# A change to a kernel

A Trainium2 kernel in raw Bass. Each change is traced through the code before it is run; then its result is given, and at the end why.

## The inputs

From the reference program:

~~~python
D_MODEL = 1024
BATCH = 1
SEQ = 512
DEPTH = 1
CHUNK = 64
HEAD_DIM = 64
N_HEADS_FOX = 8
N_HEADS_CHUNK = 8
WIDTH_FOX = N_HEADS_FOX * HEAD_DIM
WIDTH_CHUNK = N_HEADS_CHUNK * HEAD_DIM
LEFT_CHUNKS = 8
BAND_CHUNKS = LEFT_CHUNKS + 1
REL_CLIP = 128
Q_BLOCK = 128
D_FF = 2816
CONV_WIDTH = 3
LN_EPS = 1e-5
N_MOD = 6
PROJ_SIZES = (WIDTH_FOX, WIDTH_FOX, WIDTH_FOX, N_HEADS_FOX,
              WIDTH_CHUNK, WIDTH_CHUNK, WIDTH_CHUNK, D_MODEL, D_MODEL)
PROJ_COLS = sum(PROJ_SIZES)
DEPTH_2 = 2
N_MIXERS = 2
N_META = 16
N_HEADS = 16
QK_NOPE_DIM = 64
QK_ROPE_DIM = 32
QK_HEAD_DIM = QK_NOPE_DIM + QK_ROPE_DIM
V_HEAD_DIM = 64
Q_LORA_RANK = 384
KV_LORA_RANK = 256
ROPE_THETA = 10000.0
POOL_WINDOWS = (2, 4, 8, 16)
N_POOL_GROUPS = len(POOL_WINDOWS)
POOL_GROUP_DIM = D_MODEL // N_POOL_GROUPS
NORM_EPS = 1e-6
N_MLA_LAYERS = len(range(0, DEPTH_2, N_MIXERS))
N_POOL_LAYERS = DEPTH_2 - N_MLA_LAYERS
_drawn_inputs = setup_inputs
def setup_inputs(seed=0):
    out = dict(first_inputs(seed))
    for name, value in second_inputs(seed + 1).items():
        if name != "x":
            out[name + "_2"] = value
    return out
def setup_inputs(seed=0):
    import zlib
    import numpy as np
    out = dict(_drawn_inputs(seed))
    spreads = {}
    factors = {'rel_bias': 2.98, 'conv_b': 5.038, 'b_ada': 2.886, 'ffn_conv_b_2': 5.217}
    for name, (base, spread) in spreads.items():
        noise = np.random.default_rng([zlib.crc32(name.encode()), seed]).standard_normal(out[name].shape)
        drawn = base * np.exp(spread * noise) if base else spread * noise
        out[name] = __import__('jax').numpy.asarray(drawn.astype(out[name].dtype))
    for name, factor in factors.items():
        out[name] = (out[name] * factor).astype(out[name].dtype)
    return out
~~~

## The kernel

This version passes the check below. Parts that the changes do not touch are left out, as marked.

~~~python
from contextlib import ExitStack
import concourse.bass as bass
from concourse import mybir
P = 128
D = 1024
KD = D // P
S1 = 512
META = 16
S2 = S1 + META
H1 = 8
H2 = 16
FF = 2816
# ... lines 13 to 30 left out
STAGES = [
    ("qk", 4, 4), ("forget", 1, 1), ("v", 4, 2), ("merge", 12, 2), ("out", 4, 2),
    ("up_a", 4, 11), ("down_a", 12, 2),
    ("dqkv", 6, 1), ("uq", 4, 2), ("uk", 2, 1), ("uv", 2, 1), ("wo", 4, 2),
# ... lines 35 to 43 left out
BATCH = {
# ... lines 45 to 48 left out
    "uv": [(5, 0, 0), (5, 1, 3)], "wo": [(4, 3, 0)],
# ... lines 50 to 54 left out
TAILS = {"wo": (1, 4), "down_b": (1, 4), "pool": (0, 8), "down_c": (1, 4)}
# ... lines 56 to 59 left out
TAIL_N = {name: j for j, name in enumerate(TAILS)}
TAIL0 = {name: sum(n for _, n in list(TAILS.values())[:j]) for name, j in TAIL_N.items()}
def tiles_in(name, k, before=None):
    return sum(1 for n, _, p in BATCH[name][:before] for j in range(n) if (p + j) % 4 == k)
for _name, _b, _t in STAGES:
    FULL0[_name], FREE0[_name] = _f, list(_u)
    _f += sum(n - 1 for n, _, _ in BATCH[_name]) * (1 if _name in NORMS1 else TAILS.get(_name, (_t,))[0])
# ... lines 67 to 86 left out
COL2 = 512 - HALF2
HALVES = ((0, HALF2), (HALF2, S2))
FIRST = {"up_c": META - 2, "down_c": META}
POOL_LOWERS = (2, 3, 4, 5)
POOL_TILES = (((0, META), (META, P), (META + P, P)), ((HALF2, P), (HALF2 + P, P)))
BAND = P + 16
VEC, _v = {}, 0
for _name, _w in [("c", 8), ("b_ada", 48), ("ln1_g", 8), ("ln1_b", 8), ("ln2_g", 8), ("ln2_b", 8),
                  ("b_f", 1), ("qk_scale", 4), ("rel_far", 8), ("sel", 8),
                  ("mix_pre", 16), ("mix_post", 16), ("ffn_pre", 16), ("ffn_post", 16),
                  ("q_norm", 3), ("kv_norm", 2), ("pool_scale", 8), ("eps", 2),
                  ("cnt", 64), ("conv", 3 * 4 * 2 * KF)]:
    VEC[_name] = _v
    _v += _w
NVEC = _v
SET_UP = 14
# ... lines 103 to 108 stand in the diff
        def sb(name, cols, dt=F32):
            return ctx.enter_context(nc.sbuf_tensor(name, [P, cols], dt))
        def region(*tensors):
            with ExitStack() as over:
                return [over.enter_context(nc.sbuf_tensor(n, [P, c], dt)) for n, c, dt in tensors]
        def sem(name):
            return ctx.enter_context(nc.semaphore(name))
        X = sb("X", KD * S2)
        w_raw = sb("w_raw", RING * BLK)
        w_hi = sb("w_hi", RING * BLK, F32R)
        w_lo = sb("w_lo", RING * BLK, F32R)
        work = sb("work", 4 * S2)
        RS = sb("RS", S2)
        vec = sb("vec", NVEC)
        mod = sb("mod", 48)
# ... lines 124 to 136 left out
        (m_out,) = region(("m_out", KD * S2, F32))
# ... lines 138 to 174 left out
        PS = ctx.enter_context(nc.psum_tensor("PS", [P, 4, 2 * 512], F32))
# ... lines 176 to 230 left out
        ln2_ok, r02_ok, rs2_ok = halves("ln2_ok"), halves("r02_ok"), halves("rs2_ok")
        wm_ok, xh_ok, sqx_ok = halves("wm_ok"), halves("xh_ok"), halves("sqx_ok")
        th_ok, hi_ok, hh_ok = halves("th_ok"), halves("hi_ok"), halves("hh_ok")
# ... lines 234 to 239 left out
        def x1(k):
            return X[:, k * S2 + META:(k + 1) * S2]
        def ht(t, k, n=S1):
            return t[:, k * S2:k * S2 + n]
        def half(s, name=None):
            return max(HALVES[s][0], FIRST.get(name, 0)), HALVES[s][1]
        def hf(t, k, s, name=None):
            a, b = half(s, name)
            return t[:, k * S2 + a:k * S2 + b]
        def psum_half(k, s, name=None):
            a, b = half(s, name)
            return PS[:, k, COL2 + a:COL2 + b]
# ... lines 252 to 293 left out
        def wait_y1(eng, name, s, k):
            if k < 4:
                wait_out(eng, name, 0, k, 0)
            elif s == 0:
# ... lines 298 to 306 left out
        def z_tile(i, m=None):
            return z_all[:, i * D:(i + 1) * D] if m is None else z_all[:, i * D + m * P:i * D + (m + 1) * P]
# ... lines 309 to 318 left out
        def sums_at(s, c):
            return X_SUMS if (s, c) == (0, 2 * TAIL_N["pool"] + 2) else (c + 1) % 2
        def pool_ps(m, s):
            a, b = HALVES[s]
# ... lines 323 to 331 left out
        def v1(name, i):
            c = VEC[name]
            if isinstance(i, int):
                return vec[:, c + i:c + i + 1]
            return vec[:, ds(i + c, 1)]
# ... lines 337 to 341 left out
        def psum2(k):
            return PS[:, k, COL2:COL2 + S2]
# ... lines 344 to 355 left out
        def wait_half(eng, name, s, i):
# ... lines 357 to 359 left out
            elif name == "pool":
                eng.wait_ge(tail_ok[1], 6 + i + 1)
            elif m < 3:
                eng.wait_ge(tail_ok[1], {"wo": 0, "down_b": 3, "down_c": 14}[name] + m + 1)
            else:
                eng.wait_ge(w_used, BLK0[name] + 2 * NB[name] + RING)
        def wait_half_out(eng, name, s, i):
            if s == 0:
                eng.wait_ge(mo_a, TAIL0[name] + i + 1)
            else:
                bi, g = (i // 4, 0) if name == "pool" else (0, 1)
                wait_out(eng, name, bi, i % 4, g)
        def out_sem(name, bi, i):
            return free[(BATCH[name][bi][2] + i) % 4]
        class Chain:
            def __init__(self, eng, s):
                self.eng, self.s, self.base, self.k, self.g, self.per = eng, s, 0, 0, None, 0
# ... lines 377 to 379 left out
            def wait(self, back=0):
                n = self.base + self.k - back
                self.eng.wait_ge(self.s, n if self.g is None else self.g * self.per + n)
            def turn(self, g, per):
                self.base, self.k, self.g, self.per = self.base + self.k, 0, g, per
            def end(self, turns):
                assert self.k == self.per, (self.k, self.per)
                self.base, self.k, self.g = self.base + turns * self.per, 0, None
# ... lines 388 to 419 left out
        def o_psum2(par, late, sums=None):
            a, b = ((0, 256), (256, S2))[late]
            r = slice(0, P) if sums is None else slice(64 * (par ^ sums), 64 * (par ^ sums) + 64)
# ... lines 423 to 426 left out
        inv2, half2, twice2 = RS, ht(work, 2, S2), ht(work, 3, S2)
# ... lines 428 to 445 left out
        def rel_part1(t, p, par=None):
            o = (p % 2) * 512 + (par or 0) * 256
            return t[:, o:o + (512 if par is None else 256)]
# ... lines 449 to 462 left out
        def o_psum1(par=None):
            if par is not None:
# ... lines 465 to 470 left out
        def o_turned1(i=None):
            return PS[:, 3, S1:2 * S1] if i is None else PS[:, 3, S1 + i * QB:S1 + (i + 1) * QB]
# ... lines 473 to 477 left out
        def _(sp):
            for k in range(KD):
                sp.dma_start(X[:, k * S2 + META:(k + 1) * S2], xT[k]).then_inc(x_in[k], 16)
            def load_w(n, slot, at=None):
                if at is None:
                    at = n if n > BLK0["forget"] else (n + 1) % (BLK0["forget"] + 1)
                sp.wait_ge(w_lo_ok, n + 1)
                sp.dma_start(w_raw[:, slot * BLK:(slot + 1) * BLK],
                             stream[ds(at, 1)].rearrange("a p c -> p (a c)")).then_inc(w_in[slot], 16)
            def load_ada(n, slot):
                if isinstance(n, int) and n < KD:
                    pass
                elif isinstance(n, int) and n < 2 * KD:
# ... lines 491 to 494 left out
                elif isinstance(n, int) and n < 3 * KD:
# ... lines 496 to 509 left out
            sp.dma_start(X[:, :].rearrange("p (k t) -> p k t", k=KD)[:, :, 0:META],
# ... lines 511 to 538 left out
            for s in range(2):
                a, b = max(META, HALVES[s][0]), HALVES[s][1]
                for k in (0, 1, 5, 2, 3, 6, 4, 7) if s else range(KD):
                    if s and k >= LAST_DVE:
                        sp.wait_ge(pieces_ok, (3, 5, 6)[k - LAST_DVE])
                    else:
                        sp.wait_ge(xh_ok[s], TAIL_N["down_c"] * KD + k + 1)
                    sp.dma_start(yT[k][:, a - META:b - META], X[:, k * S2 + a:k * S2 + b]).then_inc(out_done, 16)
            sp.wait_ge(out_done, 2 * 16 * KD)
        @block.tensor
        def _(pe):
# ... lines 550 to 552 left out
            def spans(T, name=None):
                return [(0, S1, 0)] if T == S1 else [(*half(s, name), COL2) for s in range(2)]
# ... lines 555 to 567 left out
            def batch(name, bi, g, n, blocks, tiles, kks, cols, x, T, h_ready=None, between=None, place=None,
                      between_at=0):
                done = 0
                for bi_, b in enumerate(blocks):
# ... lines 572 to 574 left out
                    for m in range(tiles):
                        if bi_ == 0:
                            begin(name, bi, m, g)
                            if place is not None:
# ... lines 579 to 692 left out
            def attention2():
# ... lines 694 to 731 left out
                def outputs_early(p, par):
                    if p == 0 and par == 0:
                        pe.wait_ge(free[3], FREE0["wo"][3] + 1)
# ... lines 735 to 847 left out
            def half_block(name, b, s, rows, k0, x, start, stop, begin_tile=None, told=0, teller=None, h_wait=None,
# ... lines 849 to 853 left out
                for m in range(4):
                    if begin_tile is not None:
                        begin_tile(m)
                    for k in range(rows):
                        if m == 0 and h_wait is not None:
# ... lines 859 to 888 left out
            def last_pair(name, s, k0, x, h_wait, cuts=None):
                h_w, l_w, at = [], [], []
# ... lines 891 to 943 left out
            def tail1(name, x, rows, ready):
# ... lines 945 to 961 left out
                r0 = done
# ... lines 963 to 986 left out
            def head1(name, before, x, cuts=None):
                l = NORMS1[before]
                def beside(b, m):
# ... lines 990 to 993 left out
                    elif b == 1 and m == 3:
                        sums_squares(before, 1, 0, KD)
                    elif b == 2 and m == 2:
                        spread(before, 1, 2)
                    elif b == 3 and m == 0:
                        spread(before, 1, 3 if before == "out" else 4)
                    elif b == 3 and m == 1 and before == "out":
                        spread(before, 1, 4)
                for s in range(2):
# ... lines 1003 to 1008 left out
                    cut = None if cuts is None else [cuts[s]]
# ... lines 1010 to 1019 left out
                    if s:
                        last_pair(name, s, 4, x, h_wait, None if cuts is None else [cuts[s]])
            def bank_free(name, slot, s):
                wait_half_out(pe, name, s, TAILS[name][1] - 4 + slot)
            def sum_squares(name, s):
                j, n = TAIL_N[name], TAILS[name][1]
                bank_free(name, 0, s)
                if n == 4:
                    pe.wait_ge(sum4_ok, (1, 2, None, 3)[j])
                    pe.matmul(psum_half(0, s, name), ones[:, :], hf(RS, 0, s, name), start=True, stop=False)
                for m in range(n):
                    pe.wait_ge(sqm_ok[s], TAIL0[name] + m + 1)
                    last = pe.matmul(psum_half(0, s, name), ones[:, :], hf(work if n == 4 else sqx, m, s, name),
                                     start=n == 8 and m == 0, stop=m == n - 1)
                last.then_inc(sum_ok[s], 1)
            def sum_square(name, s, m):
                if m == 0:
                    bank_free(name, 0, s)
                    pe.wait_ge(sum4_ok, (1, 2, None, 3)[TAIL_N[name]])
                    pe.matmul(psum_half(0, s, name), ones[:, :], hf(RS, 0, s, name), start=True, stop=False)
                pe.wait_ge(sqm_ok[s], TAIL0[name] + m + 1)
                last = pe.matmul(psum_half(0, s, name), ones[:, :], hf(work, m, s, name), start=False, stop=m == 3)
                if m == 3:
                    last.then_inc(sum_ok[s], 1)
            def last_tiles(name, x, rows):
                nb = NB[name]
                n0 = BLK0[name] + nb
                for m in range(4):
                    for b in (nb - 2, nb - 1):
                        slot, k0 = (n0 + b) % RING, sum(rows[:b])
                        for k in range(rows[b]):
                            xh, xl = x(k0 + k)
                            last = mm3(PS[:, m, :], wtile(w_hi, slot, k, m), wtile(w_lo, slot, k, m), xh, xl,
                                       [(*half(1, name), COL2)], False, b == nb - 1 and k == rows[b] - 1)
# ... lines 1054 to 1060 left out
            def sum_x_squares(name, s, tiles=range(KD)):
                for k in tiles:
                    if k == 0:
                        bank_free(name, 1, s)
                    pe.wait_ge(sqx_ok[s], TAIL_N[name] * KD + k + 1)
                    last = pe.matmul(psum_half(1, s), ones[:, :], hf(sqx, k, s), start=k == 0, stop=k == KD - 1)
                if k == KD - 1:
                    last.then_inc(sum_ok[s], 1)
            def tail(name, x, rows):
                nb = NB[name]
                n0 = BLK0[name] + nb
                r0 = sum(rows[:nb - 4])
                def beside(b, m):
# ... lines 1074 to 1076 left out
                    if name == "wo" and (b, m) in ks:
# ... lines 1078 to 1092 left out
                for s in range(2):
                    done = r0
# ... lines 1095 to 1124 left out
            def pool_rows(i, k):
# ... lines 1126 to 1128 left out
                last = pe.matmul(PS[0:tn, z, o:o + 256], X[:, k * S2 + t0:k * S2 + t0 + tn], pool_w[:, w:w + 256],
# ... lines 1130 to 1132 left out
                elif i < 4 and k == KD - 1:
                    last.then_inc(zt_ok, 1)
            def pool_norm(s, k):
                pe.wait_ge(sqx_ok[s], TAIL_N["down_b"] * KD + k + 1)
# ... lines 1137 to 1142 left out
            def pool_tiles0():
                for k in range(KD):
                    if k % 4 == 0:
                        pe.wait_ge(w_hi_ok, BLK0["pool"] + k // 4 + 1)
                    pe.wait_ge(xh_ok[0], TAIL_N["down_b"] * KD + k + 1)
                    for i in (1, 2):
                        if k == 0:
                            bank_free("down_b", z_psum(i), 0)
                        elif k == 4:
# ... lines 1152 to 1163 left out
            def pool_tile1(i):
                z_out(pe, i - 2)
                for k in range(KD):
                    pe.wait_ge(xh_ok[1], TAIL_N["down_b"] * KD + k + 1)
                    pool_rows(i, k)
            def pool_x_squares(tiles):
                for k in tiles:
                    if k == 0:
                        pe.wait_ge(mo_a, TAIL0["pool"] + 8)
                    pe.wait_ge(sqx_ok[0], TAIL_N["pool"] * KD + k + 1)
                    last = pe.matmul(psum_half(X_SUMS, 0), ones[:, :], hf(sqx, k, 0), start=k == 0, stop=k == KD - 1)
                    if k == KD - 1:
                        last.then_inc(sum_ok[0], 1)
            def pool_square(s, m):
                pe.wait_ge(sqm_ok[s], TAIL0["pool"] + m + 1)
                last = pe.matmul(psum_half(0, s), ones[:, :], hf(sqx, m, s), start=m == 0, stop=m == 7)
                if m == 7:
                    last.then_inc(sum_ok[s], 1)
            def pool_half(s):
# ... lines 1183 to 1185 left out
                for m in range(8):
                    if s == 0 and m >= 2:
                        pe.wait_ge(mo_a, TAIL0["pool"] + m - 2 + 1)
                    elif s and m == 2:
                        pe.wait_ge(mo_a, TAIL0["pool"] + 8)
                    elif s and m >= 3:
# ... lines 1192 to 1211 left out
                    elif s:
# ... lines 1213 to 1226 left out
            pe.matmul(PS[:, 0, 512:512 + KD * META], ones[:, :], RS[:, 0:KD * META], start=True, stop=True)\
# ... lines 1228 to 1285 left out
            for k in range(3):
                pe.wait_ge(free[k], FREE0["wo"][k] + 1)
# ... lines 1288 to 1298 left out
            batch("wo", 0, 0, BLK0["wo"], range(4), 4, 2, 4, ox2, S2, (o_lo, 0), None, wo_place)
            tail("wo", ox2, (2,) * 4)
            sum_squares("wo", 1)
            head("up_b", "wo", 0, 0)
            head("up_b", "wo", 1, 0)
# ... lines 1304 to 1316 left out
        def _(gp):
# ... lines 1318 to 1435 left out
            lower_blocks(BLK0["uk"], BLK0["wo"])
            gp.wait_ge(w_lo_ok, BLK0["wo"] + RING)
# ... lines 1438 to 1443 left out
            lower_blocks(BLK0["wo"], BLK0["wo"] + 2)
            gp.wait_ge(w_lo_ok, BLK0["wo"] + 2 + RING)
            lower_qk2(0, 0)
            lower_qk2(0, 1)
            lower_blocks(BLK0["wo"] + 2, BLK0["wo"] + 4)
            lower_qk2(1, 0)
            lower_qk2(1, 1)
            with gp.Fori(1, H2 // 2 - 1) as p:
                finish_o2(p - 1, 0)
                lower_qk2(p + 1, 0)
                finish_o2(p - 1, 1)
                lower_qk2(p + 1, 1)
                lower_o2(p - 1)
            for p in (H2 // 2 - 2, H2 // 2 - 1):
                finish_o2(p, 0)
                finish_o2(p, 1)
                lower_o2(p)
            def lower_one(name, b):
# ... lines 1462 to 1468 stand in the diff
            lower_blocks(BLK0["wo"] + RING, BLK0["up_b"])
            lower_ahead("up_b")
            add_x("wo", 1)
            lower_blocks(BLK0["up_b"] + RING, BLK0["pool"])
            gp.wait_ge(w_lo_ok, BLK0["pool"] + RING)
            gp.wait_ge(w_hi_ok, BLK0["pool"] + 2)
            gp.sem_inc(w_lo_ok, 2)
            lower_pieces("up_c", 0, 4)
            add_x("pool", 1)
            lower_blocks(BLK0["up_c"] + 4, NBLK)
            def over_root(k):
                m = hf(m_out, k, 1, "down_c")
                gp.tensor_tensor(m, m, hf(RS, 0, 1, "down_c"), ALU.mult).then_inc(pieces_ok, 1)
            def add_last(k, n):
                gp.wait_ge(pieces_ok, n)
                x = hf(X, k, 1, "down_c")
                gp.tensor_tensor(x, x, hf(m_out, k, 1, "down_c"), ALU.add).then_inc(pieces_ok, 1)
            gp.wait_ge(rs2_ok[1], 7)
# ... lines 1487 to 1493 left out
        def _(act_):
# ... lines 1495 to 1515 left out
            def stage(name, g=0, take=None, done=0):
                b = RING + done
                for bi, (_, end, _) in enumerate(BATCH[name]):
# ... lines 1519 to 1521 left out
                    if take is not None:
# ... lines 1523 to 1526 left out
            def loop(name, turns, take=None, per=0):
                with act_.Fori(0, turns) as g:
                    chain.turn(g, per)
                    stage(name, g, None if take is None else lambda bi: take(g, bi))
# ... lines 1531 to 1546 left out
            def deviation(n, T, eps, bank=0, t=None):
                ln, r0 = t if t is not None else (ht(work, 2, T), ht(work, 3, T))
                act_.wait_ge(n_sq_used, cnt_["sq"])
                cnt_["ln"] += 1
                act_.activation(ln, psumT(bank, T), ACT.Ln, bias=v1("eps", eps), scale=1.0 / (n * P)).then_inc(n_ln, 1)
                act_.wait_ge(n_ln, cnt_["ln"])
                act_.activation(r0, ln, ACT.Exp, scale=-0.5).then_inc(n_r0, 1)
            def take_first(name):
# ... lines 1555 to 1557 left out
                def take(_):
                    for m in range(4):
                        wait_tile(act_, name, 0, m)
                        tile = full_row(m_out, m, name)
                        copy(tile, PS[:, m, COL2 + FIRST.get(name, 0):COL2 + S2]).then_inc(out_sem(name, 0, m), 1)
# ... lines 1563 to 1579 left out
            def take_half(name, s, tiles=range(4)):
                if s == 0:
                    act_.wait_ge(sum4_ok, cnt_["four"])
                for i in tiles:
                    wait_half(act_, name, s, i)
                    act_.activation(hf(work, i, s, name), psum_half(i, s, name), ACT.Square).then_inc(sqm_ok[s], 1)
                    gain = v1("ffn_post", KD + 4 + i) if s and name == "down_c" and 4 + i >= LAST_DVE else 1.0
                    copy(hf(m_out, i + 4, s, name), psum_half(i, s, name), gain).then_inc(free[i] if s else mo_a, 1)
            def root(s, c, name=None):
                act_.wait_ge(sum_ok[s], c)
                act_.activation(hf(work, 2, s, name), psum_half(sums_at(s, c), s, name), ACT.Ln, bias=v1("eps", 1),
                                scale=1.0 / D).then_inc(ln2_ok[s], 1)
                act_.wait_ge(ln2_ok[s], c)
                act_.activation(hf(work, 3, s, name), hf(work, 2, s, name), ACT.Exp, scale=-0.5)\
                    .then_inc(r02_ok[s], 1)
            def square_x(name, s, tiles=range(KD)):
                for k in tiles:
                    act_.wait_ge(xh_ok[s], TAIL_N[name] * KD + k + 1)
                    act_.activation(hf(sqx, k, s), hf(X, k, s), ACT.Square).then_inc(sqx_ok[s], 1)
            def round_h(s, base, k):
                act_.wait_ge(th_ok[s], base + k + 1)
                copy(hf(H_hi, k, s), hf(work, k % 2, s)).then_inc(hi_ok[s], 1)
            def grow_pool(b):
# ... lines 1603 to 1606 left out
                for kk in range(4):
                    w = w_raw[:, slot * BLK + kk * 256:slot * BLK + (kk + 1) * 256]
                    ins = copy(pool_w[:, (4 * b + kk) * 256:(4 * b + kk + 1) * 256], w, v1("mix_pre", KD + 4 * b + kk))
# ... lines 1610 to 1617 left out
            def root_pool(s):
                act_.wait_ge(sum_ok[s], 4)
                act_.activation(zcol(s, 1), zstat(s), ACT.Ln, bias=v1("eps", 1), scale=1.0 / D).then_inc(ln2_ok[s], 1)
                act_.wait_ge(ln2_ok[s], 4)
                act_.activation(zcol(s, 2), zcol(s, 1), ACT.Exp, scale=-0.5).then_inc(r02_ok[s], 1)
            def take_z(i):
                s, tn = (0, POOL_TILES[0][i][1]) if i < 3 else (1, POOL_TILES[1][i - 3][1])
                act_.wait_ge(rs2_ok[s], 4)
# ... lines 1626 to 1629 left out
            def square_out(s, m):
                wait_half(act_, "pool", s, m)
                act_.activation(hf(sqx, m, s), pool_ps(m, s), ACT.Square, scale=v1("pool_scale", m))\
                    .then_inc(sqm_ok[s], 1)
            def take_out(m):
                copy(hf(m_out, m, 1), pool_ps(m, 1), v1("pool_scale", m)).then_inc(free[m % 4], 1)
            def split(n, T, hi, scale=None, shift=None):
                for k in range(n):
                    cnt_["t"] += 1
                    act_.wait_ge(t_ok, cnt_["t"])
                    if scale is not None:
# ... lines 1641 to 1736 left out
            def ffn(up, down, T, layer, mid0, behind_first=None, behind_up=None):
                a = FIRST.get(down, 0)
                def take(g, u, behind_taps=None):
                    act_.wait_ge(midl_ok, g * 2 + (mid0 + 1))
                    for m in range(4):
                        wait_tile(act_, up, 0, m, g)
                        c = layer * 8 * KF + 4 * m
                        act_.activation(ht(work, m, T)[:, a:], u(m)[:, a:], ACT.Identity,
                                        bias=v1("conv", g * 16 + (c + 3)), scale=v1("conv", g * 16 + (c + 2)))\
                            .then_inc(y_ok, 1)
                    if behind_taps is not None:
# ... lines 1748 to 1775 left out
            def squares1(l, s, ks=range(KD)):
                for k in ks:
                    act_.wait_ge(c1_ok, tile1(l, s, k))
                    act_.activation(h1(sqx, k, s), h1(X, k, s), ACT.Square).then_inc(sq1_ok, 1)
            def root1(l, s, second):
# ... lines 1781 to 1784 left out
                else:
                    act_.activation(col1(s, 4), stat1(s, 4), ACT.Ln, bias=v1("eps", 0), scale=1.0 / D)\
                        .then_inc(stat1_ok[s], 1)
                act_.wait_ge(stat1_ok[s], n + 1)
                ln, r0 = (12, 13) if second else (4, 5)
                act_.activation(col1(s, r0), col1(s, ln), ACT.Exp, scale=-0.5).then_inc(stat1_ok[s], 1)
            def take_row1(l, s, i):
                act_.wait_ge(row1_ok, value1(l, s, i))
                to = {2: h1(RS, 0, s), 3: gate[:, s * HALF1:(s + 1) * HALF1], 4: h1(work, 3, s)}[i]
                copy(to, spread1(i, s)).then_inc(rc1_ok, 1)
            def affine1(s, k):
                act_.wait_ge(z1_ok, tile1(1, s, k))
                x = h1(X, k, s)
                act_.activation(x, x, ACT.Identity, bias=v1("ln2_b", k), scale=v1("ln2_g", k)).then_inc(xp1_ok, 1)
# ... lines 1799 to 1856 left out
            with act_.Fori(0, 4) as g:
                for b in range(RING, 2 * RING - 1):
                    upper("qk", b, g)
                for m in range(4):
                    wait_tile(act_, "qk", 0, m, g)
                    act_.activation(QK[:, ds((g * 4 + m) * S1, S1)], psum1(m), ACT.Copy,
                                    scale=v1("qk_scale", g)).then_inc(free[m], 1)
# ... lines 1864 to 1898 left out
            def behind_first():
                grow_first()
                act_.wait_ge(meta_in, 16)
                act_.activation(RS[:, 0:KD * META].rearrange("p (k t) -> p k t", k=KD), metas(X), ACT.Square)\
                    .then_inc(meta_ok, 1)
            def behind_up():
                act_.wait_ge(meta_ok, 3)
                act_.activation(RS[:, 160:176], RS[:, 144:160], ACT.Ln).then_inc(meta_ok, 1)
                act_.wait_ge(meta_ok, 4)
                act_.activation(RS[:, 176:192], RS[:, 160:176], ACT.Exp, scale=-0.5).then_inc(meta_ok, 1)
                act_.wait_ge(meta_ok, 5 + KD)
                copy(metas(H_hi), RS[:, 256:256 + KD * META].rearrange("p (k t) -> p k t", k=KD)).then_inc(meta_ok, 1)
# ... lines 1911 to 1971 left out
            for k in range(4):
                act_.wait_ge(free[k], FREE0["wo"][k] + 1)
# ... lines 1974 to 2042 left out
            act_.wait_ge(rs2_ok[1], 7)
            copy(psum_half(1, 1, "down_c"), hf(RS, 0, 1, "down_c")).then_inc(ln2_ok[1], 1)
        @block.vector
        def _(v):
# ... lines 2047 to 2065 left out
            def norm(n, T, eps, src=None, xc=None, bank=0, t=None, read=None):
# ... lines 2067 to 2069 left out
                a, b, r0 = t if t is not None else (ht(work, 0, T), ht(work, 1, T), ht(work, 3, T))
                rs = RS[:, 0:T]
                v.wait_ge(n_ln, cnt_["r0"])
# ... lines 2073 to 2078 left out
                v.wait_ge(n_r0, cnt_["r0"])
# ... lines 2080 to 2083 left out
                v.scalar_tensor_tensor(rs, a, 1.5, r0, ALU.add, ALU.mult).then_inc(n_rs, 1)
                v.wait_ge(n_rs, cnt_["r0"])
# ... lines 2086 to 2104 left out
            def ada_part(c, g=None, ks=None):
                for k in ks if ks is not None else range(ADA_DVE if g is None else KD):
# ... lines 2107 to 2112 left out
                    w, a = ada_rows_of(c, k), ada_sum(c) if g is None else XC[:, 0:D]
                    if k == 0:
                        ins = v.tensor_scalar(a, w, cond[:, 0:1], None, ALU.mult)
                    else:
                        if g is None:
# ... lines 2118 to 2120 left out
                        to = ada_acc[:, :] if g is not None and k == KD - 1 else a
                        ins = v.scalar_tensor_tensor(to, w, cond[:, k:k + 1], a, ALU.mult, ALU.add)
                    ins.then_inc(ada_used, 1)
            def ada_out(c, part, told=None):
# ... lines 2125 to 2139 left out
                if told is not None:
# ... lines 2141 to 2156 left out
            def over_deviation(src):
                return lambda k, out: v.tensor_tensor(out, src(k), RS[:, 0:S1], ALU.mult)
            hh, hl = (lambda k: ht(H_hi, k)), (lambda k: ht(H_lo, k))
            def weigh_xc(k):
                x = ht(XC, k)
                v.scalar_tensor_tensor(x, x, modp[:, 8 + k:9 + k], RS[:, 0:S1], ALU.mult, ALU.mult).then_inc(t_ok, 1)
# ... lines 2163 to 2189 left out
            chain.done(v.tensor_reduce(lnc[:, 16:17], PS[:, 2, 512:512 + KD], AX.X, ALU.add))
# ... lines 2191 to 2210 left out
            for h in range(8):
                v.tensor_scalar(sel_bf[:, h * P:(h + 1) * P], ones[:, :], v1("sel", h), None, ALU.mult)\
                    .then_inc(set_up, 1)
            v.wait_ge(lnw_ok, 10)
            for l in range(2):
                chain.done(v.tensor_reduce(
                    lnc[:, 8 * l:8 * l + 8], PS[:, 2, 512 + 64 * l:576 + 64 * l].rearrange("p (k j) -> p j k", j=8),
                    AX.X, ALU.add))
# ... lines 2219 to 2248 left out
            def attention1():
                def far(p):
                    v.wait_ge(rel_in, 16 * (p - FOX1 + 1))
                    for par in range(2):
                        x = rel_raw[:, par * 256:(par + 1) * 256]
                        v.tensor_scalar(x, x, v1("rel_far", 2 * (p - FOX1) + par), None, ALU.subtract)\
                            .then_inc(rel_ok, 1)
                def maximum(n):
# ... lines 2257 to 2261 left out
                    v.tensor_reduce(small[:, c:c + 2], both, AX.X, ALU.max, negate=True).then_inc(nmax1_ok, 1)
# ... lines 2263 to 2296 left out
            def attention2():
                pairs, U = H2 // 2, 10
                def maximum(p, t):
# ... lines 2300 to 2302 left out
                    v.tensor_reduce(small[0:qn, t % 2:t % 2 + 1], scores2(t), AX.X, ALU.max, negate=True)\
# ... lines 2304 to 2325 left out
                def step(p, t, first, last):
# ... lines 2327 to 2329 left out
                    elif pos == 0 and par:
                        weights(p, t - 1, first)
                    elif pos == 0 and not first:
# ... lines 2333 to 2335 left out
                    elif not last:
# ... lines 2337 to 2375 left out
            def take_half1(name, part, s):
                for m in range(4):
                    wait_tail1(v, name, s, m)
                    x = h1(X, 4 + m, s)
# ... lines 2380 to 2400 left out
            def centre1(l, s, ks=range(KD)):
                for k in ks:
                    if k == 0:
                        v.wait_ge(row1_ok, value1(l, s, 0))
                    x = h1(X, k, s)
                    v.tensor_tensor(x, x, spread1(0, s), ALU.add).then_inc(c1_ok, 1)
            def gain1(s, ks=range(KD)):
                for k in ks:
# ... lines 2409 to 2412 left out
                    x = h1(X, k, s)
                    chain.done(v.scalar_tensor_tensor(x, x, v1("ln1_g", k), spread1(1, s), ALU.mult, ALU.add))
            def newton(s, r0, x, out):
                a, r0 = col1(s, 6), col1(s, r0)
                chain.done(v.scalar_tensor_tensor(a, r0, -0.5, r0, ALU.mult, ALU.mult))
# ... lines 2418 to 2420 left out
                chain.done(v.scalar_tensor_tensor(col1(s, out), a, 1.5, r0, ALU.add, ALU.mult))
# ... lines 2422 to 2454 left out
            def over1(l, s, k):
# ... lines 2456 to 2458 left out
                x = h1(X, k, s)
                v.tensor_tensor(x, x, h1(RS, 0, s), ALU.mult).then_inc(z1_ok, 1)
            def make1(l, s, k):
                x, w, r = h1(X, k, s), h1(work, k % 2, s), h1(work, 3, s)
# ... lines 2463 to 2469 left out
                else:
                    v.wait_ge(xp1_ok, KD + KD * s + k + 1)
                    ins = v.scalar_tensor_tensor(w, x, v1("mix_pre", k), r, ALU.mult, ALU.mult)
# ... lines 2473 to 2514 left out
            def ffn(up, T, layer, y0, mid0, a=0):
                def body(g, psum=lambda m: psumT(m, T)):
                    for j in range(2):
                        for tap in range(2):
                            for m in (2 * j, 2 * j + 1):
                                if tap == 0:
                                    v.wait_ge(y_ok, g * 4 + (y0 + m + 1))
                                elif m == 2 * j:
# ... lines 2523 to 2526 left out
                                w = v1("conv", g * 16 + (layer * 8 * KF + 4 * m + 1 - tap))
# ... lines 2528 to 2539 left out
                if T == S1:
                    body(0, turn0)
                    add_means()
                    with v.Fori(1, 11) as g:
                        chain.turn(g, 4)
                        chain.base -= 4
# ... lines 2546 to 2553 left out
            chain.done(v.tensor_reduce(RS[:, 128:144], PS[:, 0, 512:512 + KD * META].rearrange("p (k t) -> p t k", t=META),
                                       AX.X, ALU.add))
            chain.wait()
            v.tensor_scalar(RS[:, 144:160], RS[:, 128:144], 1.0 / D, RMS_EPS, ALU.mult, ALU.add).then_inc(meta_ok, 1)
            v.wait_ge(meta_ok, 5)
            chain.done(v.scalar_tensor_tensor(RS[:, 192:208], RS[:, 176:192], -0.5, RS[:, 176:192], ALU.mult, ALU.mult))
            chain.wait()
            chain.done(v.tensor_tensor(RS[:, 192:208], RS[:, 192:208], RS[:, 144:160], ALU.mult))
            chain.wait()
            chain.done(v.scalar_tensor_tensor(RS[:, 208:224], RS[:, 192:208], 1.5, RS[:, 176:192], ALU.add, ALU.mult))
            chain.wait()
            for k in range(KD):
                v.scalar_tensor_tensor(RS[:, 256 + k * META:256 + (k + 1) * META], X[:, k * S2:k * S2 + META],
                                       v1("mix_pre", k), RS[:, 208:224], ALU.mult, ALU.mult).then_inc(meta_ok, 1)
            v.wait_ge(meta_ok, 6 + KD)
            v.tensor_tensor(metas(H_lo), RS[:, 256:256 + KD * META].rearrange("p (k t) -> p k t", k=KD),
                            metas(H_hi).bitcast(F32), ALU.subtract).then_inc(meta_ok, 1)
            take_first1("down_a", 5)
            norm1("down_a", 5)
            def scaled(src, gain, i0):
                return lambda k, out: v.scalar_tensor_tensor(out, src(k), v1(gain, i0 + k), RS[:, :],
                                                             ALU.mult, ALU.mult)
            def add_four(n4, name=None):
                v.wait_ge(sq4_ok, 4 * n4)
                w = [full_row(work, i, name) for i in range(4)]
                rs = full_row(RS, 0, name)
                chain.done(v.tensor_tensor(rs, w[0], w[1], ALU.add))
# ... lines 2581 to 2587 stand in the diff
                v.wait_ge(r02_ok[s], c)
                chain.done(v.scalar_tensor_tensor(a_, r0, -0.5, r0, ALU.mult, ALU.mult))
# ... lines 2590 to 2596 stand in the diff
                if TAILS[name][1] == 8 or k >= 4:
                    wait_half_out(v, name, s, k if TAILS[name][1] == 8 else k - 4)
                if k >= 2:
# ... lines 2600 to 2605 stand in the diff
                    if k < KD:
                        weigh(name, s, gain, i0, k)
                    if k:
                        v.wait_ge(wm_ok[s], j * KD + k)
                        x = hf(X, k - 1, s, name)
# ... lines 2611 to 2620 stand in the diff
                v.tensor_tensor(hf(H_lo, k, s), hf(work, k % 2, s), hf(H_hi, k, s).bitcast(F32), ALU.subtract)\
# ... lines 2622 to 2641 stand in the diff
                        make_h(1, base, p0, k)
                    if k:
                        lower_h(1, base, h0, k - 1)
            def make_bands():
                wide = BAND + 16
                def ones_of(i):
                    return ht(work, i // 3)[:, i % 3 * wide:(i % 3 + 1) * wide]
                def cut_of(g):
                    o = 2 * wide + 16 * g
                    return ht(work, 1)[:, o:o + 16]
                v.wait_ge(midl_ok, 2 * KF + 1)
                chain.done(v.memset(ht(work, 0)[:, 0:3 * wide], 0.0))
                chain.done(v.memset(ht(work, 1)[:, 0:2 * wide], 0.0))
                chain.wait()
                chain.done(v.tensor_copy(ones_of(0)[:, 16:16 + P], ident[:, :]))
# ... lines 2657 to 2672 left out
            def root_pool(s):
# ... lines 2674 to 2676 left out
                a, r0 = zcol(s, 3), zcol(s, 2)
                chain.done(v.scalar_tensor_tensor(a, r0, -0.5, r0, ALU.mult, ALU.mult))
# ... lines 2679 to 2681 left out
                v.scalar_tensor_tensor(zcol(s, 4), a, 1.5, r0, ALU.add, ALU.mult).then_inc(rs2_ok[s], 1)
                v.wait_ge(rs2_ok[s], 4)
# ... lines 2684 to 2698 left out
            def take_out(m, s=0):
                v.wait_ge(sqm_ok[s], TAIL0["pool"] + m + 1)
                v.tensor_scalar(hf(m_out, m, s), pool_ps(m, s), v1("pool_scale", m), None, ALU.mult)\
# ... lines 2702 to 2713 left out
            def take_uq(g, bi, j):
# ... lines 2715 to 2718 left out
                v.scalar_tensor_tensor(Q2[rows, o:o + S2], PS[rows, m, COL2:COL2 + S2], (NOPE + ROPE) ** -0.5,
# ... lines 2720 to 2766 left out
            root(0, 1)
            weigh_and_add("wo", 0, "mix_post", 0)
            before_up("wo", "mix_post", 0, 0, 0, 0)
# ... lines 2770 to 2772 left out
            root(0, 3)
            weigh_and_add("down_b", 0, "ffn_post", 0)
            root(1, 3)
# ... lines 2776 to 2782 left out
            root(0, 5)
            def other_half(k):
                if k == 2:
                    root_pool(1)
                elif k == 4:
# ... lines 2788 to 2796 left out
            def last_adds():
                name, j = "down_c", TAIL_N["down_c"]
                wait_half_out(v, name, 1, 3)
                for k in range(LAST_DVE + 1):
                    if k < LAST_DVE:
                        if k >= 2:
                            v.wait_ge(xh_ok[1], j * KD + k - 1)
                        if k == 1:
                            v.wait_ge(ln2_ok[1], 8)
                        v.scalar_tensor_tensor(psum_half(2 + k % 2, 1, name), hf(m_out, k, 1, name),
                                               v1("ffn_post", KD + k), psum_half(1, 1, name) if k else hf(RS, 0, 1, name),
                                               ALU.mult, ALU.mult)\
                            .then_inc(wm_ok[1], 1)
                    if k:
                        v.wait_ge(wm_ok[1], j * KD + k)
                        x = hf(X, k - 1, 1, name)
                        v.tensor_tensor(x, x, psum_half(2 + (k - 1) % 2, 1, name), ALU.add).then_inc(xh_ok[1], 1)
            add_four(3, "down_c")
            root(0, 7, "down_c")
            weigh_and_add("down_c", 0, "ffn_post", KD)
            root(1, 7, "down_c")
# ... lines 2818 to 2822 left out
def weight_stream(np, w):
    out = np.zeros((NSTREAM, P, BLK), np.float32)
    at = [0]
    def put(block):
        flat = block.transpose(1, 0, 2).reshape(P, -1)
        out[at[0], :, :flat.shape[1]] = flat
        at[0] += 1
    def cut(m, c0, width, kk=2):
# ... lines 2831 to 2875 left out
    assert at[0] == NBLK, (at[0], NBLK)
    return out
def vector_table(np, w):
# ... lines 2879 to 2889 left out
    for name, src in (("mix_pre", "norm_mix_pre_2"), ("mix_post", "norm_mix_post_2"),
                      ("ffn_pre", "norm_ffn_pre_2"), ("ffn_post", "norm_ffn_post_2"),
# ... lines 2892 to 2936 left out
~~~

## The check

Each version is built for the chip and then run in the instruction-level simulator with its race detector on. The run must end, and the outputs must be finite and agree with the reference within bounds. A version can fail by a data race, a semaphore race, a deadlock, NaN or inf, wrong values, a read of memory that it has not written, or a refusal by the build. The simulator fills memory that was never written with NaN and refuses most reads of bytes that still belong to an earlier tile.

## Change 1, to the kernel above

~~~diff
--- before.py
+++ after.py
@@ -103,6 +103,7 @@
 ADA_ORDER = (1, 0, 2, 3, 4, 5)
 ADA_PE = (5, 6, 7)
 ADA_DVE = KD - len(ADA_PE)
+WEIGH_ADD = 6
 LAST_DVE = 5
 def program(nc, xT, meta, stream, ada, vecs, consts, rel, rope, yT):
     with ExitStack() as ctx:
@@ -1462,7 +1463,7 @@
                 lower(BLK0[name] + b, (BLK0[name] + b) % RING)
             def add_x(name, s):
                 j = TAIL_N[name]
-                for k in range(KD):
+                for k in range(WEIGH_ADD):
                     gp.wait_ge(wm_ok[s], j * KD + k + 1)
                     x = hf(X, k, s, name)
                     gp.tensor_tensor(x, x, hf(work, k % 2, s, name), ALU.add).then_inc(xh_ok[s], 1)
@@ -2581,7 +2582,7 @@
                 chain.done(v.tensor_tensor(w[2], w[2], w[3], ALU.add))
                 chain.wait()
                 v.tensor_tensor(rs, rs, w[2], ALU.add).then_inc(sum4_ok, 1)
-            def root(s, c, name=None):
+            def root(s, c, name=None, out=None):
                 a_, b_, r0 = (hf(work, i, s, name) for i in (0, 1, 3))
                 v.wait_ge(ln2_ok[s], c)
                 chain.done(v.tensor_scalar(b_, psum_half(sums_at(s, c), s, name), 1.0 / D, RMS_EPS, ALU.mult, ALU.add))
@@ -2590,7 +2591,8 @@
                 chain.wait()
                 chain.done(v.tensor_tensor(a_, a_, b_, ALU.mult))
                 chain.wait()
-                v.scalar_tensor_tensor(hf(RS, 0, s, name), a_, 1.5, r0, ALU.add, ALU.mult).then_inc(rs2_ok[s], 1)
+                v.scalar_tensor_tensor(hf(RS, 0, s, name) if out is None else out, a_, 1.5, r0, ALU.add, ALU.mult)\
+                    .then_inc(rs2_ok[s], 1)
                 v.wait_ge(rs2_ok[s], c)
             def weigh(name, s, gain, i0, k):
                 j = TAIL_N[name]
@@ -2600,6 +2602,24 @@
                     v.wait_ge(xh_ok[s], j * KD + k - 1)
                 v.scalar_tensor_tensor(hf(work, k % 2, s, name), hf(m_out, k, s, name), v1(gain, i0 + k),
                                        hf(RS, 0, s, name), ALU.mult, ALU.mult).then_inc(wm_ok[s], 1)
+            def weigh_ps(name, gain, i0, base, k):
+                j, n = TAIL_N[name], TAILS[name][1]
+                if n == 8 or k >= 4:
+                    wait_half_out(v, name, 1, k if n == 8 else k - 4)
+                if 2 <= k < WEIGH_ADD:
+                    v.wait_ge(xh_ok[1], j * KD + k - 1)
+                elif k > WEIGH_ADD:
+                    v.wait_ge(xh_ok[1], j * KD + k)
+                elif k == WEIGH_ADD:
+                    v.wait_ge(th_ok[0], base + KD)
+                out = hf(work, k % 2, 1, name) if k < WEIGH_ADD else psum_half(2, 1, name)
+                v.scalar_tensor_tensor(out, hf(m_out, k, 1, name), v1(gain, i0 + k), psum_half(3, 1, name),
+                                       ALU.mult, ALU.mult).then_inc(wm_ok[1], 1)
+                if k >= WEIGH_ADD:
+                    v.wait_ge(wm_ok[1], j * KD + k + 1)
+                    v.wait_ge(xh_ok[1], j * KD + k)
+                    x = hf(X, k, 1, name)
+                    v.tensor_tensor(x, x, psum_half(2, 1, name), ALU.add).then_inc(xh_ok[1], 1)
             def weigh_and_add(name, s, gain, i0, between=None):
                 j = TAIL_N[name]
                 for k in range(KD + 1):
@@ -2611,10 +2631,11 @@
                         v.tensor_tensor(x, x, hf(work, (k - 1) % 2, s, name), ALU.add).then_inc(xh_ok[s], 1)
                     if between is not None:
                         between(k)
-            def make_h(s, base, i0, k):
+            def make_h(s, base, i0, k, rs=None):
                 if k >= 2:
                     v.wait_ge(hh_ok[s], base + k - 1)
-                v.scalar_tensor_tensor(hf(work, k % 2, s), hf(X, k, s), v1("ffn_pre", i0 + k), hf(RS, 0, s),
+                v.scalar_tensor_tensor(hf(work, k % 2, s), hf(X, k, s), v1("ffn_pre", i0 + k),
+                                       hf(RS, 0, s) if rs is None else rs,
                                        ALU.mult, ALU.mult).then_inc(th_ok[s], 1)
             def lower_h(s, base, h0, k):
                 v.wait_ge(hi_ok[s], h0 + k + 1)
@@ -2622,20 +2643,26 @@
                     .then_inc(hh_ok[s], 1)
             def before_up(name, gain, i0, base, h0, p0, at=2, behind_tile=None):
                 c = 2 * TAIL_N[name]
-                root(0, c + 2)
+                rs0 = None
+                if name == "wo":
+                    o = COL2 + HALVES[1][0]
+                    rs0 = PS[:, 2, o:o + HALVES[0][1]]
+                    wait_half_out(v, name, 1, 2)
+                root(0, c + 2, None, rs0)
                 for k in range(KD + 1):
                     if k < KD:
-                        make_h(0, base, p0, k)
+                        make_h(0, base, p0, k, rs0)
                     if k:
                         lower_h(0, base, h0, k - 1)
                     if k == at:
-                        root(1, c + 1)
+                        wait_half_out(v, name, 1, TAILS[name][1] - 1)
+                        root(1, c + 1, None, psum_half(3, 1))
                     if k > at:
-                        weigh(name, 1, gain, i0, k - at - 1)
+                        weigh_ps(name, gain, i0, base, k - at - 1)
                     if behind_tile is not None:
                         behind_tile(k)
                 for k in range(KD - at, KD):
-                    weigh(name, 1, gain, i0, k)
+                    weigh_ps(name, gain, i0, base, k)
                 root(1, c + 2)
                 for k in range(KD + 1):
                     if k < KD:
~~~

### Trace

1. Hunks in order.
 - H1 adds `WEIGH_ADD = 6`.
 - H2 cuts GpSimd's `add_x` from 8 to 6 tiles (waits `wm_ok[s]`, increments `xh_ok[s]`).
 - H3 and H4 give `root` an optional output in place of the RS half.
 - H5 adds `weigh_ps`: reads m_out and `psum_half(3, 1)`, writes work or `psum_half(2, 1)`, and adds tiles 6 and 7 to X on the Vector engine.
 - H6 lets `make_h` take its root row from elsewhere.
 - H7: for "wo", `before_up` puts the half-0 root in `PS[:, 2, ...]`, puts the half-1 root in `psum_half(3, 1)`, adds two `wait_half_out` waits, and calls `weigh_ps`.

2. Geometry. `POOL_TILES` covers 0 to 16+128+128 = 272 and then `HALF2` plus 256, so HALF2 = 272 fits S2 = 528, and COL2 = 240. Each slot of PS holds 1024 fp32, which is two banks. Half 0 of slot k is columns 240:512, bank 2k. Half 1 is 512:768, bank 2k+1. `rs0` starts at COL2 + 272 = 512 and is 272 wide: 512:784, inside bank 5. `psum_half(2, 1)` is also bank 5, and `psum_half(3, 1)` is bank 7.

3. Operand rules. `make_h` reads X from SBUF and `rs0` from PSUM. `weigh_ps` reads m_out from SBUF and bank 7, writing work or bank 5. The add reads X and bank 5. Each has one PSUM tensor input, and the Trainium skill's PSUM page allows VectorE one. All writes look fp32. In `root`, the last instruction reads work only and writes PSUM. GpSimd still touches only X and work, as its ban from PSUM requires.

4. Semaphore walk for "wo", j = 0, half 1.
 - Trip k=0: write work 0, `wm_ok[1]` = 1; GpSimd adds, `xh_ok[1]` = 1.
 - k=1: work 1, no wait.
 - k=2: waits `xh_ok[1]` >= 1, so the add that read work 0 is over.
 - k=5: waits >= 4, which frees work 1.
 - k=6: waits `th_ok[0]` >= base + 8, writes bank 5, `wm_ok` = 7, waits for 7, then waits `xh_ok` >= 6 (all GpSimd adds), adds, `xh_ok` = 7.
 - k=7: waits `xh_ok` >= 7, so the reader of bank 5 has finished; writes, `wm_ok` = 8, adds, `xh_ok` = 8.
 The total of 8 is what `square_x` and `sum_x_squares` expect. Vector increments only after the six GpSimd ones are observed, so no wait can be met by a different mixture.

5. Does the next GpSimd user mix counts? `add_x("pool", 1)` waits `wm_ok[1]` >= 17, past the 16 from "wo" and "down_b". Vector has by then passed every earlier `xh_ok[1]` wait in its own order. With j = 2 the walk of step 4 repeats from 16: k=7 waits >= 23, and the end is 24. The count stays consistent.

6. Can tile 6 overwrite `rs0` while `make_h(0, ..., 7)` reads it? With at=2 the loop runs weigh tiles 0 to 5 at k=3 to 8, and tiles 6 and 7 come after. All eight `make_h(0)` are issued before, and `v.wait_ge(th_ok[0], base + KD)` demands their completion. For "wo" the call gives base 0, the same base that `round_h` counts from. That overlap is excluded.

7. Is bank 5 idle when `root(0, 2, None, rs0)` writes? The last tail users of slot 2 half 1 are the PE tile, then ScalarE's Square and its copy, which increments `free[2]`. ScalarE takes them in strict order, and `wait_half_out(v, name, 1, 2)` waits for that copy. The PE's remaining tail work goes to bank 7 for tile 3. The sums go to `psum_half(0, ...)` and `psum_half(1, ...)`: banks 0, 1, 2, 3. None is bank 5.

8. Is bank 7 idle at `root(1, c+1, None, psum_half(3, 1))`? The wait for tile `TAILS[name][1] - 1` is tile 3 for "wo", and tile 7 (batch 1, `free[3]`) for "pool". ScalarE's half-1 copy frees the "wo" tile, and the Vector engine's `take_out` frees the "pool" tile. For "pool", the last reader of bank 5 is tile 7's `take_out`, which the same wait covers. `X_SUMS` is used with `psum_half(X_SUMS, 0)`, an even bank, so it meets neither 5 nor 7.

9. Can the PE enter banks 5 or 7 early with the next head? `head("up_b", "wo", 0, 0)` is half 0: even banks. `head(..., 1, 0)` needs half-1 H rows. Those come from `make_h(1)`, after `root(1, c + 2)`, whose `ln2_ok[1]` follows `sum_ok[1]`, which needs all eight `xh_ok[1]`. The last reads of banks 5 and 7 complete before the last `xh_ok[1]` increment. The body of `head` is left out, but a half-1 product without its operand would be wrong in the passing code as well. That dependence orders the reuse.

10. RS. Who wanted RS half 0 from `root(0, 2)`? The printed reader is `make_h(0)`, which now gets `rs0`. The half-1 result of `root(1, c+1)` was read by `weigh`, now by `weigh_ps` from bank 7. `root(1, c + 2)` still writes RS half 1 before `make_h(1)`, whose call passes no `rs`. No printed read is left on a stale RS row.

11. Scratch in `root(1, c + 2)`: it writes work 0 and 1 of half 1. Their last readers are GpSimd's adds 4 and 5, finished by `xh_ok` >= 6. `root(1, c+1)` waits for `rs2_ok[1]` before tile 0 overwrites work 0, as its tail `v.wait_ge(rs2_ok[s], c)` shows. This wait also publishes the PSUM root row before it is read.

12. Deadlock at the second new wait: half-1 tile 3's copy sits right behind its Square in `take_half`, and `root(1, c + 1)` already needs all those squares. The wait adds one instruction of ScalarE work and no cycle. In "pool" the half-1 `take_out` order on ScalarE is only partly visible. `weigh` already needed all eight pool copies before the second half-1 root, but the new wait precedes the first, so the exact position is unseen.

13. Deadlock at the first new wait: Vector now stops before `root(0, 2)` until ScalarE copies tile 2 of half 1. Does that copy need anything Vector issues later? On the PE, `tail("wo", ...)` and `sum_squares("wo", 1)` come before `head("up_b", ...)`, so tile 2 needs no new H. On ScalarE a cycle would need `round_h(0, ...)` placed before `take_half("wo", 1, ...)` reaches tile 2. Those ScalarE lines are left out. The printed parts give no such order, and half-1 squares were already needed by Vector at k=2, when only `make_h(0)` tiles 0 to 2 exist. At most three rounds could precede them. This is the one open spot.

14. Leftover callers. `add_x` is called for "wo" and "pool" only. If either tail still used plain `weigh`, tiles 6 and 7 would go unadded. "wo" visibly goes through `before_up`; the "pool" call is in left-out lines. `weigh_and_add` keeps its own eight adds.

15. Weighing. Banks, operands, counts and scratch close on printed lines. The riskiest new access is the reuse of bank 5, first for `rs0` and then for tiles 6 and 7; it is closed by `wait_half_out(v, name, 1, 2)` and `v.wait_ge(th_ok[0], base + KD)`. A remaining doubt is ScalarE's unseen order around the early wait, which would show as a deadlock. The forecast is a pass.

Verdict before the run: it passes the check (chance of passing: 77 in 100).

### Result

The version passed the check. It also gave the right result on a Trainium2 chip.

## Why change 1 passed

A near version deadlocked:

~~~text
DeadlockException: Deadlock detected!
simulate(): machine quiescent with 71 timeline(s) still parked — deadlock:
  core 0 I-10513: parked on SemWait { wait: SyncWait { sync_type: semaphore, id: 222, ant_name: Some("wm_ok_b"), wait_mode: sem_ge_imm, wait_value: Some(1), wait_reg: None }, receive_overhead_ns: 35 }
  core 0 I-12417: parked on SemWait { wait: SyncWait { sync_type: semaphore, id: 224, ant_name: Some("xh_ok_b"), wait_mode: sem_ge_imm, wait_value: Some(1), wait_reg: None }, receive_overhead_ns: 8 }
[cut]
~~~

From that version to this one:

~~~diff
--- before.py
+++ after.py
@@ -2611,5 +2611,5 @@
                 elif k > WEIGH_ADD:
                     v.wait_ge(xh_ok[1], j * KD + k)
-                else:
+                elif k == WEIGH_ADD:
                     v.wait_ge(th_ok[0], base + KD)
                 out = hf(work, k % 2, 1, name) if k < WEIGH_ADD else psum_half(2, 1, name)
~~~

The riskiest part is the split of the eight half-1 tiles. GpSimd adds tiles 0 to 5, and the Vector engine adds 6 and 7 through `psum_half(2, 1, name)`, the bytes where `rs0` lies for "wo". Tile 6 must not write there until all eight `make_h(0, ...)` have read `rs0`. `v.wait_ge(th_ok[0], base + KD)` orders that, under `elif k == WEIGH_ADD`.

The guard matters as much as the wait. With `at` = 2, `weigh_ps` for tile 0 is issued in the loop trip k = 3, when only `make_h` tiles 0 to 3 are issued. `th_ok[0]` can then reach only base + 4. In the near version, `else` also caught tiles 0 and 1, so tile 0 waited for base + 8 ahead of the Vector instructions that would raise it.

Its message fits: one timeline is parked on `wm_ok_b` >= 1 (likely the GpSimd wait in `add_x`) and one on `xh_ok_b` >= 1. The Vector wait itself is not in the uncut lines, but its guard is the only line that differs between the two versions. In this version tiles 0 and 1 skip the wait. Tile 6 comes after the loop, with all eight `make_h` issued. The deciding rule comes from the code: a wait must not precede, on its own queue, the increments it needs.

The trace in hindsight. The forecast was right. Steps 4 and 6 decided it: tiles 0 and 1 pass without the `th_ok` wait, and tile 6 meets it after all eight `make_h(0, ...)`. Recomputed, 4 (waits of 1, 4, 6 and 7), 5 (17, 23, 24) and 6 (trips 3 to 8) agree with the code. Step 9 rested on the left-out body of `head`, steps 12 and 13 on left-out ScalarE lines, and step 14 on the left-out "pool" call. The pass settles the deadlock doubt of steps 12 and 13, and unadded "pool" tiles would have left `xh_ok[1]` short of what `square_x` waits for and shown as a deadlock. The trace named no second fault.

To carry over. When a helper called inside another loop gains a wait on a semaphore that the same engine raises in that loop, list which calls take the branch and compare the awaited value with the increments already issued at the earliest such call. Check too that the wait still precedes the first overwrite it protects.
